# A change to a kernel

A Trainium2 kernel in raw Bass. Each change is traced through the code before it is run; then its result is given, and at the end why.

## The inputs

From the reference program:

~~~python
D_MODEL = 2048
BATCH = 1
SEQ = 256
DEPTH = 1
HEAD_DIM = 128
NSA_HEADS = 8
NSA_KV_HEADS = 2
CMP_LEN = 32
CMP_STRIDE = 16
CMP_HIDDEN = 2 * HEAD_DIM
SEL_BLOCK = 64
SEL_TOP_N = 16
NSA_WINDOW = 512
NSA_Q_CHUNK = 64
SWA_HEADS = 8
SWA_KV_HEADS = 2
SWA_WINDOW = 128
MOBA_HEADS = 8
MOBA_KV_HEADS = 2
MOBA_BLOCK = 256
MOBA_TOP_K = 3
MOBA_Q_CHUNK = 16
BAND_BLOCK = 128
N_BUCKETS = 32
BUCKET_MAX_DIST = 128
TOTAL_HEADS = NSA_HEADS + SWA_HEADS + MOBA_HEADS
N_BRANCHES = 3
MIX_WIDTH = NSA_HEADS * HEAD_DIM
D_FF = 4 * D_MODEL
RMS_EPS = 1e-6
NEG_INF = -1e30
FORCE_SCORE = 1e30
TINY = 1e-30
SPLIT_POINTS = tuple(int(v) for v in np.cumsum(SPLIT_SIZES)[:-1])
D_IN = sum(SPLIT_SIZES)
DEPTH_2 = 2
CHUNK = 64
Q_BLOCK = 128
NORM_EPS = 1e-6
A_HEADS = 8
A_HEAD_DIM = 128
IDX_HEADS = 16
IDX_DIM = 64
TOPK_MAX = 256
POOL_WINDOWS = (2, 4, 8, 16)
POOL_GROUP = 256
POOL_WIDTH = POOL_GROUP * len(POOL_WINDOWS)
C_HEADS = 8
Q_LORA = 512
KV_LORA = 256
QK_NOPE = 128
QK_ROPE = 64
def setup_inputs(seed=0):
    out = dict(first_inputs(seed))
    for name, value in second_inputs(seed + 1).items():
        if name != "x":
            out[name + "_2"] = value
    return out
def setup_inputs(seed=0):
    import zlib
    import numpy as np
    out = dict(_drawn_inputs(seed))
    spreads = {}
    factors = {'swa_sinks': 4.01,
     'norm_mix': 3.519,
     'q_norm_g_2': 8.0,
     'kv_norm_g_2': 4.335,
     'lru_ba_2': 200.0,
     'lru_bx_2': 153.408,
     'lru_conv_b_2': 64.0,
     'lru_wa_2': 35.768,
     'lru_lambda_2': 26.432,
     'lru_conv_w_2': 8.0,
     'lru_wx_2': 8.0}
    for name, (base, spread) in spreads.items():
        noise = np.random.default_rng([zlib.crc32(name.encode()), seed]).standard_normal(out[name].shape)
        drawn = base * np.exp(spread * noise) if base else spread * noise
        out[name] = jnp.asarray(drawn.astype(out[name].dtype))
    for name, factor in factors.items():
        out[name] = (out[name] * factor).astype(out[name].dtype)
    return out
~~~

## The kernel

This version passes the check below. Parts that the changes do not touch are left out, as marked.

~~~python
from contextlib import ExitStack
import numpy as np
import concourse.bass as bass
from concourse import mybir
F32 = mybir.dt.float32
F32R = mybir.dt.float32r
I32 = mybir.dt.int32
ALU = mybir.AluOpType
ACT = mybir.ActivationFunctionType
AX = mybir.AxisListType.X
P = 128
TOK = 256
D = 2048
KT = D // P
# ... lines 15 to 18 left out
RING = 8
SPLIT = 4
CHUNK = 1024
A_TAIL = 268
AB_TAIL = 368
BW = 512
NCH = 8
# ... lines 26 to 31 left out
BC_COLS = 1536
# ... lines 33 to 70 left out
    k1, k0 = np.arange(256)[None, :], np.arange(128)[None, :]
# ... lines 72 to 85 left out
def build_program(nc, d):
    with ExitStack() as ctx:
        def sb(name, shape, dt=F32):
            return ctx.enter_context(nc.sbuf_tensor(name, shape, dt))
        def sem(name):
            return ctx.enter_context(nc.semaphore(name))
        xres = sb("xres", [P, 2, D])
        rows_guard = [nc.sbuf_tensor("l_rows", [P, 2, KT * TOK], F32), nc.sbuf_tensor("m_rows", [P, 2, KT * TOK], F32)]
# ... lines 94 to 100 stand in the diff
        raw_guard.__exit__(None, None, None)
        w_lo = sb("w_lo", [P, RING, CHUNK], F32R)
        w_hi = sb("w_hi", [P, RING, CHUNK], F32R)
        ident = sb("ident_sb", [P, P])
# ... lines 105 to 111 left out
        main = sb("main", [P, 11136])
        ps = ctx.enter_context(nc.psum_tensor("ps", [P, 8, 512], F32))
        scr = nc.dram_tensor("bias_rows", [24, BIAS_ROWS, 384], F32, kind="Internal").ap()
        def view(tensor, off, *dims):
            n = int(np.prod(dims))
            v = tensor[:, off:off + n]
            if len(dims) == 2:
                v = v.rearrange("p (a b) -> p a b", a=dims[0])
            if len(dims) == 3:
                v = v.rearrange("p (a b c) -> p a b c", a=dims[0], b=dims[1])
            return v
        raw_in = [sem(f"raw_in{i}") for i in range(RING)]
        hi_done, lo_done, chunk_used = sem("hi_done"), sem("lo_done"), sem("chunk_used")
        acc_free = sem("acc_free")
        rows_ready = sem("rows_ready")
        tp_done, thi_done, lhs_ready = sem("tp_done"), sem("thi_done"), sem("lhs_ready")
# ... lines 128 to 132 left out
        cw_ready, cmp_gelu, cmp_pe, cmp_done = sem("cw_ready"), sem("cmp_gelu"), sem("cmp_pe"), sem("cmp_done")
        merged = sem("merged")
        dve_seq, squares_done, pool_seq = sem("dve_seq"), sem("squares_done"), sem("pool_seq")
        stat_v, stat_a = sem("stat_v"), sem("stat_a")
        tt_done, half_out, x_rows, xt_pe, xt_hi, xt_lo, norm_v = [sem(n) for n in (
            "tt_done", "half_out", "x_rows", "xt_pe", "xt_hi", "xt_lo", "norm_v")]
        post_v, post_a, next_v, next_a = [sem(n) for n in ("post_v", "post_a", "next_v", "next_a")]
        at_t, at_qk, at_s, at_l, at_mx, at_e, at_r, at_p = [sem("at_" + n) for n in ("t", "qk", "s", "l", "mx", "e", "r", "p")]
        at_pt, at_ptc, at_pv, at_pvg, at_ohi, at_o = [sem("at_" + n) for n in ("pt", "ptc", "pv", "pvg", "ohi", "o")]
        out_st = sem("out_st")
        pool_pe, pool_dve, pool_act, lru_pe, conv_ready = [sem(n) for n in ("pool_pe", "pool_dve", "pool_act", "lru_pe", "conv_ready")]
        sp_v, sp_a = sem("sp_v"), sem("sp_a")
# ... lines 145 to 153 stand in the diff
        at_sum = [st[:, 46 + 2 * j:48 + 2 * j] for j in range(3)]
        at_den = [st[:, 52 + 2 * j:54 + 2 * j] for j in range(3)]
# ... lines 156 to 159 left out
        tp4 = ps[:, 4:6, :].rearrange("p a (b c) -> p (a b) c", b=2)
        def acc(par, w=BW):
            return ps[:, 2 * par:2 * par + 2, 0:w]
# ... lines 163 to 181 left out
        nsink = st[:, 96:104]
        TA = {"qk": qk, "pp": pp, "pt": pt, "nsink": nsink, "bt": (2, 3), "bs": (4, 5), "bp": (6,), "bo": (7,)}
# ... lines 184 to 190 stand in the diff
        oh_cmp = late[:, 408:920]
        m_rev = late[0:24, 920:1304]
# ... lines 193 to 200 left out
        def wait(eng, s, v):
            if not isinstance(v, int) or v > 0:
                eng.wait_ge(s, v)
# ... lines 204 to 207 left out
        def load_block(sp, q, w, row0, col, width=BW, nch=NCH, k0=0, kt=2):
            for c in range(nch):
                rows = w[row0 + P * kt * c:row0 + P * kt * (c + 1), :]
# ... lines 211 to 223 left out
        def split_lo(dve, q, ks):
            for k in ks:
                n = width(q, k)
                dve.wait_ge(hi_done, 8 * q + k + 1)
                if n == 0:
                    dve.wait_ge(lo_done, 8 * q + k)
                    dve.sem_inc(lo_done, 1)
                    continue
                nc.vector.tensor_tensor(w_lo[:, k % RING, 0:n], raw[:, k % RING, 0:n], w_hi[:, k % RING, 0:n].bitcast(F32),
                                        ALU.subtract).then_inc(lo_done, 1)
        def mm_chunk(pe, q, k, lhs, kts, out, first, last, w=BW):
            pe.wait_ge(lo_done, 8 * q + k + 1)
            hi = w_hi[:, k % RING, 0:len(kts) * w].rearrange("p (a b) -> p a b", b=w)
            lo = w_lo[:, k % RING, 0:len(kts) * w].rearrange("p (a b) -> p a b", b=w)
            for j, kt in enumerate(kts):
                for tt in range(2):
                    xh = lhs[0][:, kt, tt * P:(tt + 1) * P]
                    xl = lhs[1][:, kt, tt * P:(tt + 1) * P]
                    o = out[:, tt, :]
                    nc.tensor.matmul(o, xh, hi[:, j, :], start=first and j == 0, stop=False)
                    nc.tensor.matmul(o, xh, lo[:, j, :], start=False, stop=False)
                    m = nc.tensor.matmul(o, xl, hi[:, j, :], start=False, stop=last and j == len(kts) - 1)
            m.then_inc(chunk_used, 1)
        def x_bank(i, j):
            return ps[:, 4 + 2 * (i % 2) + j // 2, P * (j % 2):P * (j % 2 + 1)]
        def mm_half(pe, q, k, lhs, kts, out, tt, first, last, w=BW):
            pe.wait_ge(lo_done, 8 * q + k + 1)
            hi = w_hi[:, k % RING, 0:len(kts) * w].rearrange("p (a b) -> p a b", b=w)
            lo = w_lo[:, k % RING, 0:len(kts) * w].rearrange("p (a b) -> p a b", b=w)
            o = out[:, tt, :]
            for j, kt in enumerate(kts):
                xh = lhs[0][:, kt, tt * P:(tt + 1) * P]
                xl = lhs[1][:, kt, tt * P:(tt + 1) * P]
                nc.tensor.matmul(o, xh, hi[:, j, :], start=first and j == 0, stop=False)
# ... lines 258 to 263 stand in the diff
            m = mm_half(pe, q, k, lhs, kts, out, 0, first, last, w)
            if last:
# ... lines 266 to 268 left out
            mm_half(pe, q, k, lhs, kts, out, 1, first, last, w).then_inc(chunk_used, 1)
        def mm_block(pe, q, u, par, lhs, k0=0, nch=NCH, kt0=0, w=BW, hook=None, need=None, turns=None,
                     hook_at=1, each=None, turn_at=1, rows=False):
            if turns is not None:
                turns(0)
            wait(pe, acc_free, u - 1)
            for c in range(nch):
                if turns is not None:
                    if c % 2 == 0:
                        pe.wait_ge(lhs_half, HALVES.index(need[1]) + c // 2 + 1)
                    else:
                        pe.wait_ge(lhs_ready, need[1] + c // 2 + 1)
                    if c % 2 == turn_at and c < 6:
                        turns(c // 2 + 1)
                elif need is not None and c % 2 == 0:
                    pe.wait_ge(need[0], need[1] + c // 2 + 1)
                kts = (kt0 + 2 * c, kt0 + 2 * c + 1)
                if rows and c == nch - 1:
                    mm_rows(pe, q, k0 + c, lhs, kts, acc(par, w), False, True, w)
                else:
                    mm_chunk(pe, q, k0 + c, lhs, kts, acc(par, w), c == 0, c == nch - 1, w)
                if c == hook_at and hook is not None:
                    hook()
                if each is not None:
                    each(c)
        def turn(pe, t, rows, ready, n=4):
            pe.wait_ge(*ready)
            wait(pe, lhs_ready, t)
            for j in range(n):
                for tt in range(2):
                    m = nc.tensor.transpose(tp4[:, j, tt * P:(tt + 1) * P], rows[:, tt, j * P:(j + 1) * P], ident[:])
            m.then_inc(tp_done, 1)
        def turn_hi(act, t, dst, gain=None, n=4):
            act.wait_ge(tp_done, t + 1)
            if gain is None:
                i = nc.scalar.activation(dst[0], tp4, ACT.Copy)
            else:
                for j in range(n):
                    i = nc.scalar.activation(dst[0][:, j, :], tp4[:, j, :], ACT.Copy, scale=gain[:, j:j + 1])
                    if j == 1 and n == 4:
                        i.then_inc(thi_half, 1)
            i.then_inc(thi_done, 1)
        def turn_lo(dve, t, dst, gain=None, n=4):
            if gain is None or n < 4:
                dve.wait_ge(thi_done, t + 1)
            if gain is None:
                i = nc.vector.tensor_tensor(dst[1], tp4, dst[0].bitcast(F32), ALU.subtract)
            else:
                for j in range(n):
                    if n == 4 and j == 0:
                        dve.wait_ge(thi_half, HALVES.index(t) + 1)
                    if n == 4 and j == 2:
                        dve.wait_ge(thi_done, t + 1)
                    i = nc.vector.scalar_tensor_tensor(dst[1][:, j, :], tp4[:, j, :], gain[:, j:j + 1],
                                                       dst[0][:, j, :].bitcast(F32), ALU.mult, ALU.subtract)
                    if n == 4 and j == 1:
                        i.then_inc(lhs_half, 1)
            i.then_inc(lhs_ready, 1)
        def tiles(lhs, kt):
            return (lhs[0][:, kt:kt + 4, :], lhs[1][:, kt:kt + 4, :])
        def gains(name, layer=0):
            a = PACK[name] + 16 * layer
            return pk[:, a:a + 16]
        class Unit:
            def __init__(self, q, k, v, bias, out, qt, kt, scale=SM, new_q=True, new_k=True, gate=None, sink=None,
                         first=True, last=True, w=(256, 128), rope=None):
# ... lines 335 to 442 left out
        def dve_attend(dve, us, n0, g0, T, chain, between=None):
# ... lines 444 to 510 left out
        relu_h = [late[:, 3328 + 384 * j:3712 + 384 * j] for j in range(2)]
        sel_mask, lim = main[:, 4176:4560], main[:, 4560:4944]
        ki2, kiT = view(main, 10400, 2, P), main[:, 10656:10912]
# ... lines 514 to 519 stand in the diff
        gpost_mix = late[:, 0:D]
        junk = [late[:, 2944 + BW * j:2944 + BW * (j + 1)] for j in range(2)]
        zc = view(main, 0, 2, CD_X)
# ... lines 523 to 532 left out
        pos_i, pos_f, freq_sb = sb("pos_i", [P, 2], I32), main[:, 10688:10690], main[:, 10690:10722]
        ang, revs, cosv, sinv, half = [view(main, 10368 + 64 * j, 2, 32) for j in range(5)]
        rq1, rq2 = view(late, 3072, 2, 8, 32), view(late, 3584, 2, 8, 32)
# ... lines 536 to 542 stand in the diff
        N_B, N_C, N_END = len(ua), len(ua) + 8, len(ua) + 16
        E_B = turned_by(ua, len(ua) - 1)
        E_C, E_D, E_L = E_B + 8, E_B + 16, E_B + 24
        G_B, G_C, G_END = 8, 16, 24
        N_SMALL = 13
# ... lines 548 to 554 stand in the diff
                   [zab[:, tt, 2048 + HD * h:2048 + HD * (h + 1)] for tt in range(2)], sel_mask, (mh[0][:, h, :], mh[1][:, h, :]),
                   TD["qk"][h % 2][:, 0:TOK], TD["qk"][h % 2][:, TOK:2 * TOK])
              for h in range(HEADS)]
# ... lines 558 to 568 left out
        AB_BLOCKS = [(AB_KI + AB_TAIL * j, AB_TAIL) for j in range(3)] + [(AB_QI + BW * j, BW) for j in range(2)]
# ... lines 570 to 574 left out
        A_BLOCKS = ((1024, BW), (0, BW), (512, BW), (1536, BW), (2048, A_TAIL), (2048 + A_TAIL, A_TAIL))
# ... lines 576 to 589 left out
        AMID_A, AMID_B, AMID_C = (4, 1, 32), (36, 1, 48), (4, 2, 28)
        OUT_ORDER = [(b, 1) for b in (1, 2, 3)] + [(0, 1), (0, 0)] + [(b, 0) for b in (1, 2, 3)]
        OUT_PARTS, OUT_ENDS = 12, (20, 24, 28, 32)
# ... lines 593 to 768 left out
        def _(pe):
# ... lines 770 to 852 left out
            def merge_chunks(c0, c1):
                for c in range(c0, c1):
                    n, k = c // 12, c % 12
                    j = k if k < 8 else k - 8
                    rows, kts = lh if k < 8 else mh, (2 * j, 2 * j + 1)
# ... lines 858 to 878 left out
            for n in range(4):
                q, u = Q_M + 12 + 3 * (n // 2), U_M + 16 + 2 * n
                hook = None
                if n > 0:
                    def hook(n=n):
                        turn(pe, T_MIX + n - 1, mix[n - 1], (merged, 5 + n))
# ... lines 885 to 888 left out
            for b in range(4):
                def hook(b=b):
                    if b == 0:
# ... lines 892 to 922 stand in the diff
                if b == 1:
                    pe.wait_ge(pool_dve, 2)
                pw = raw[:, b, :].rearrange("p (k c) -> p k c", k=4)
                for j in range(4):
# ... lines 927 to 931 left out
                    if (b, j) == (0, 0):
                        m.then_inc(chunk_used, 2)
# ... lines 934 to 1010 left out
            def last_chunks(s, q, k, kt0, out, first):
                for i in range(4):
                    kt = kt0 + 2 * i
                    m = mm_half(pe, q, k + i, mh, (kt, kt + 1), out, 0, first and i == 0, i == 3)
                m.then_inc(tt_done, 1)
                for i in range(4):
                    kt = kt0 + 2 * i
                    m = mm_half(pe, q, k + i, mh, (kt, kt + 1), out, 1, first and i == 0, i == 3)
                    m.then_inc(chunk_used, 1)
                    if s < 3 and i > 1:
                        turn_half(s, i - 2)
            def first_block(s, q, k, out):
                def turned(c, tt):
                    pe.wait_ge(xt_lo, 16 * s + 2 * X_TURNS.index((c // 2, tt)) + c % 2 + 1)
                for c in range(4):
                    turned(c, 0)
                    mm_half(pe, q, k + c, lh, (2 * c, 2 * c + 1), out, 0, c == 0, False)
                    if c > 1:
                        turn_half(s, c)
                for c in range(4):
                    turned(c, 1)
                    m = mm_half(pe, q, k + c, lh, (2 * c, 2 * c + 1), out, 1, c == 0, False)
                    m.then_inc(chunk_used, 1)
                    turn_half(s, 4 + c)
# ... lines 1035 to 1071 stand in the diff
                    pe.wait_ge(squares_done, 64)
                else:
                    pe.wait_ge(lru_a, n)
                if n == 2:
                    pe.wait_ge(lo_done, 8 * Q_CD + CD_W + 2)
                pe.wait_ge(lru_v, 1 + h)
                pe.wait_ge(raw_in[(CD_W + x) % RING], 16 * (Q_CD + (CD_W + x) // RING + 1))
# ... lines 1079 to 1119 left out
            for c in range(4):
# ... lines 1121 to 1123 left out
                if c == 1:
                    turn(pe, T_CD + 7, zx[:, :, 0:BW], (acc_free, U_Y1 + 1))
            pe.wait_ge(lhs_ready, T_CD + 7)
            pe.wait_ge(acc_free, U_KU + 3)
# ... lines 1128 to 1134 stand in the diff
            def squares(rows, col, sums):
                for tt in range(2):
                    wait(act, squares_done, aseq[0] - 1)
                    aseq[0] += 1
                    i = nc.scalar.activation(ps[:, 6 + tt, 0:rows.shape[2]], rows[:, tt, :], ACT.Square,
                                             accum_out=sums[:, tt, col:col + 1]).then_inc(squares_done, 1)
            def square(row, total):
                wait(act, squares_done, aseq[0] - 1)
                aseq[0] += 1
                nc.scalar.activation(junk[aseq[0] % 2], row, ACT.Square, scale=float(D) ** -0.5,
# ... lines 1145 to 1148 left out
            def root(k, out, mean):
                act.wait_ge(stat_v, 2 * k + 1)
                nc.scalar.activation(out, mean, ACT.Sqrt).then_inc(stat_a, 1)
            def scaled(b, u, used, dst, scale, par, w=BW, func=ACT.Copy, row0=None):
                act.wait_ge(*((chunk_used, used) if row0 is None else (row0_pe, row0)))
                for tt in range(2):
                    if tt == 1 and row0 is not None:
                        act.wait_ge(chunk_used, used)
                    i = nc.scalar.activation(dst(tt), acc(par, w)[:, tt, :], func, scale=scale[:, tt:tt + 1])
                    if tt == 0 and row0 is not None:
                        i.then_inc(row0_free, 1)
                i.then_inc(acc_free, 1)
# ... lines 1161 to 1207 left out
            def bc_amid(plan, i):
                done, before = amid(plan, i - 1), amid(plan, i - 2)
# ... lines 1210 to 1222 left out
            def merge_amid(i):
                done, before = amid(AMID_C, i - 1), amid(AMID_C, i - 2) if i > 0 else 0
# ... lines 1225 to 1243 left out
            for n in range(4):
                gate_unit(Q_M + 12 + 3 * (n // 2), n % 2, U_M + 16 + 2 * n)
                turn_hi(act, T_MIX + n, tiles(mh, 4 * n))
            for b in range(4):
                split_hi(act, Q_O + b, range(6, 12))
                act.wait_ge(acc_free, U_O + b + 1)
                squares(xres[:, :, BW * b:BW * (b + 1)], b, ssp)
                split_hi(act, Q_O + b, (12, 13))
# ... lines 1252 to 1264 stand in the diff
                        act.wait_ge(acc_free, u + 5 + b)
# ... lines 1266 to 1276 stand in the diff
            def pool_in(b):
                act.wait_ge(pool_seq, 1)
                act.wait_ge(tp_done, T_PU + b + 1)
                wait(act, pool_pe, b)
                nc.scalar.activation(pu[:, :, PAD:], tp4, ACT.Copy).then_inc(thi_done, 1)
            def pool_hi(b):
                act.wait_ge(pool_dve, 2 + 3 * b)
                nc.scalar.activation(mh[0][:, 8 + 4 * b:12 + 4 * b, :], pb[:, :, PAD:], ACT.Copy).then_inc(pool_act, 1)
            def index_step(p):
                if p == 0:
                    act.wait_ge(ix_t, 1)
                    nc.scalar.activation(kiT, ps[:, 5, 0:TOK], ACT.Copy).then_inc(ix_q, 1)
# ... lines 1289 to 1346 left out
            def x_hi(s, i, gain):
                b, tt = X_TURNS[i]
                act.wait_ge(xt_pe, 8 * s + i + 1)
                for j in range(4):
                    k = 4 * b + j
                    m = nc.scalar.activation(lh[0][:, k, P * tt:P * (tt + 1)], x_bank(i, j), ACT.Copy,
                                             scale=gain[:, k:k + 1])
# ... lines 1354 to 1376 left out
            def ffn(s, q, o, u, t, c0, layer):
                act.wait_ge(gain_in, 16 * (4 + 4 * layer))
                for g in range(2):
# ... lines 1380 to 1405 stand in the diff
                                nc.scalar.activation(mh[0][:, 4 * j:4 * j + 4, :], cg, ACT.Copy).then_inc(hid_hi, 1)
                    for b in range(4):
# ... lines 1408 to 1515 left out
        def _(dve):
            seq = [0]
            def chain(i):
                seq[0] += 1
                i.then_inc(dve_seq, 1)
                dve.wait_ge(dve_seq, seq[0])
# ... lines 1522 to 1611 left out
            def merge_amid(i):
                done, before = amid(AMID_C, i - 1), amid(AMID_C, i - 2) if i > 0 else 0
# ... lines 1614 to 1623 left out
            def branch_unit(q, e, u, dst, merges=None):
# ... lines 1625 to 1627 left out
                if merges is not None:
                    wait(dve, merged, merges)
                nc.vector.tensor_tensor(dst, sg, acc(1), ALU.mult).then_inc(acc_free, 1)
# ... lines 1631 to 1634 left out
            for n in range(4):
                branch_unit(Q_M + 12 + 3 * (n // 2), n % 2, U_M + 16 + 2 * n + 1, ybuf, merges=5 + n)
                turn_lo(dve, T_MIX + n, tiles(mh, 4 * n))
            def add_x(q, u, b):
# ... lines 1639 to 1645 stand in the diff
                split_lo(dve, Q_O + b, (12, 13))
                if b == 3:
# ... lines 1648 to 1669 stand in the diff
            chain(nc.vector.tensor_reduce(ST["tmp0"], ssp2, AX, ALU.add))
            dve.wait_ge(stat_v, 6)
            chain(nc.vector.tensor_tensor(ST["tmp1"], ST["rstd"], ST["rstd"], ALU.mult))
            chain(nc.vector.tensor_tensor(ST["tmp0"], ST["tmp0"], ST["tmp1"], ALU.mult))
            nc.vector.tensor_scalar(ST["mean2"], ST["tmp0"], 1.0 / D, EPS, ALU.mult, ALU.add).then_inc(stat_v, 1)
            dve.wait_ge(stat_a, 4)
            chain(nc.vector.reciprocal(ST["rstd2"], ST["root2"]))
            nc.vector.tensor_tensor(ST["rstd12"], ST["rstd"], ST["rstd2"], ALU.mult).then_inc(stat_v, 1)
            split_lo(dve, Q_AB, range(6, 14))
            dve.wait_ge(tp_done, T_X1 + 4)
            for tt in range(2):
                nc.vector.tensor_scalar(xres[:, tt, :], xres[:, tt, :], ST["rstd"][:, tt:tt + 1], None, ALU.mult)
# ... lines 1682 to 1773 left out
            def store_m(used, u, par, b, add):
                dve.wait_ge(chunk_used, used)
                dve.wait_ge(acc_free, u)
                o = macc[:, :, BW * b:BW * (b + 1)]
                if add:
                    i = nc.vector.tensor_tensor(o, acc(par), o, ALU.add)
                else:
                    i = nc.vector.tensor_copy(o, acc(par))
                i.then_inc(acc_free, 1)
# ... lines 1783 to 1854 left out
            def mixer_out(q, o, u, r, us, n, g, parts):
                def out_amid(i):
                    done = amid(AMID_OUT, i - 1)
                    if i > 0 and done % 4 == 0 and done > amid(AMID_OUT, i - 2):
                        n, to = done // 4 - 1, parts[done // 4 - 1]
# ... lines 1860 to 1871 left out
                for b, end in enumerate(OUT_ENDS[:3]):
                    to = end + SPLIT + b // 2 * 2
                    split_lo(dve, q, range(o + at, o + to))
                    at = to
                    dve.wait_ge(chunk_used, 8 * q + o + end)
                    dve.wait_ge(acc_free, u + 3 + b)
                    to, a = macc[:, :, BW * b:BW * (b + 1)], acc((3 + b) % 2)
                    if b == 0:
                        nc.vector.tensor_copy(to, a).then_inc(acc_free, 1)
                    else:
# ... lines 1882 to 1908 stand in the diff
                                dve.wait_ge(hid_hi, n)
                                nc.vector.tensor_tensor(mh[1][:, 4 * j:4 * j + 4, :], cg, mh[0][:, 4 * j:4 * j + 4, :].bitcast(F32),
                                                        ALU.subtract).then_inc(hid_ready, 1)
                    for b in range(4):
                        x = q + 12 * g + 8 + b
# ... lines 1914 to 1920 stand in the diff
            seam(0, Q_F0, O2, 2, U_ABO + 6, 0, parts_d[2], gpost_mix, gains("ffn_pre"))
            ffn(Q_F0, O2, U_F0, T_F0, 0, 0)
# ... lines 1923 to 2089 left out
~~~

## The check

Each version is built for the chip and then run in the instruction-level simulator with its race detector on. The run must end, and the outputs must be finite and agree with the reference within bounds. A version can fail by a data race, a semaphore race, a deadlock, NaN or inf, wrong values, a read of memory that it has not written, or a refusal by the build. The simulator fills memory that was never written with NaN and refuses most reads of bytes that still belong to an earlier tile. The race detector takes semaphore waits and drains, with what follows from them, as order. Queue order serves between TensorE's matmuls and transposes, except in the row-tile case below; on another engine it does not order a compute instruction's write after an earlier compute instruction's read, whatever the distance. It also counts as data races, when nothing orders them, two engines on one PSUM bank and 32-partition quadrant, reads included; two matmuls from different row tiles of one tiling mode into one bank and quadrant; and two Pool instructions in which different Q7 cores both read or both write the same 16 partitions, the cores being counted from each operand's start partition. A wait on an engine's compute instruction covers its earlier compute instructions. Most reads of SBUF or PSUM bytes last written under another tensor's name are refused, padding included.

## Change 1, to the kernel above

~~~diff
--- before.py
+++ after.py
@@ -94,7 +94,8 @@
         l_rows, m_rows = [g.__enter__() for g in rows_guard]
         for g in reversed(rows_guard):
             g.__exit__(None, None, None)
-        lh = (sb("l_hi", [P, KT, TOK], F32R), sb("l_lo", [P, KT, TOK], F32R))
+        l_both = sb("l_both", [P, 2, KT, TOK], F32R)
+        lh = (l_both[:, 0], l_both[:, 1])
         mh = (sb("m_hi", [P, KT, TOK], F32R), sb("m_lo", [P, KT, TOK], F32R))
         raw_guard = nc.sbuf_tensor("raw", [P, RING, CHUNK], F32)
         raw = raw_guard.__enter__()
@@ -145,9 +146,12 @@
         ix_rows, ix_t, ix_q, ix_s, ix_r, ix_d = [sem("ix_" + n) for n in ("rows", "t", "q", "s", "r", "d")]
         conv_a, conv_m, hid_hi, hid_ready = [sem(n) for n in ("conv_a", "conv_m", "hid_hi", "hid_ready")]
         aux_in, lru_v, lru_a, rope_v, rope_a = [sem(n) for n in ("aux_in", "lru_v", "lru_a", "rope_v", "rope_a")]
+        mlp_a, mlp_hi, mlp_lo = sem("mlp_a"), sem("mlp_hi"), sem("mlp_lo")
+        rb_v, rb_pe, rb_a, z_a, z_v, conv_z, conv_d = [sem(n) for n in ("rb_v", "rb_pe", "rb_a", "z_a", "z_v", "conv_z", "conv_d")]
         row0_pe, row0_free = [sem(n) for n in ("row0_pe", "row0_free")]
         ST = {n: st[:, 2 * i:2 * i + 2] for i, n in enumerate(
             ("mean", "root", "rstd", "mean2", "root2", "rstd2", "rstd12", "rq", "rkv", "tmp0", "tmp1", "tmp2"))}
+        rstd_sq = ST["rq"]
         ssp = st[:, 24:32].rearrange("p (a b) -> p a b", a=2)
         ssp2 = st[:, 32:40].rearrange("p (a b) -> p a b", a=2)
         at_nmx = [st[:, 40 + 2 * j:42 + 2 * j] for j in range(3)]
@@ -184,7 +188,7 @@
         mix = [view(main, 1024 * n, 2, BW) for n in range(4)]
         sg = view(main, 4096, 2, BW)
         ybuf = view(main, 5120, 2, BW)
-        hid = view(main, 6144, 2, BW)
+        hid = view(main, 6144, 4, TOK)
         gwide = late[:, 0:D]
         rel_sb = late[0:32, 0:24]
         oh_rev = late[0:32, 24:408]
@@ -258,6 +262,25 @@
                 nc.tensor.matmul(o, xh, lo[:, j, :], start=False, stop=False)
                 m = nc.tensor.matmul(o, xl, hi[:, j, :], start=False, stop=last and j == len(kts) - 1)
             return m
+        def mm_turned(pe, q, k, kts, banks, first, last):
+            pe.wait_ge(lo_done, 8 * q + k + 1)
+            hi = w_hi[:, k % RING, :].rearrange("p (a b) -> p a b", b=BW)
+            lo = w_lo[:, k % RING, :].rearrange("p (a b) -> p a b", b=BW)
+            for j, kt in enumerate(kts):
+                for t, bk in enumerate(banks):
+                    o = ps[:, bk, :].rearrange("p (a b) -> p a b", a=2)
+                    cols = slice(P * t, P * (t + 1))
+                    nc.tensor.matmul(o, hi[:, j, cols], l_both[:, :, kt, :], start=first and j == 0, stop=False)
+                    m = nc.tensor.matmul(o[:, 0, :], lo[:, j, cols], lh[0][:, kt, :], start=False, stop=last and j == len(kts) - 1)
+            m.then_inc(chunk_used, 1)
+        def turned_block(pe, q, u, banks, k0=0, need=None, hook=None):
+            wait(pe, acc_free, u - 1)
+            for c in range(NCH):
+                if need is not None and c % 2 == 0:
+                    pe.wait_ge(need[0], need[1] + c // 2 + 1)
+                mm_turned(pe, q, k0 + c, (2 * c, 2 * c + 1), banks, c == 0, c == NCH - 1)
+                if hook is not None:
+                    hook(c)
         def mm_rows(pe, q, k, lhs, kts, out, first, last, w=BW, free=None):
             if free is not None:
                 pe.wait_ge(row0_free, free[0])
@@ -514,6 +537,11 @@
         wi_s, top1, top0 = main[:, 10912:10944], main[:, 10944:10952], main[:, 10952:10960]
         macc = view(main, 0, 2, D)
         hid2 = view(main, 4096, 2, BW)
+        z4, z4_banks = view(main, 4096, 4, TOK), view(main, 4096, 2, 2, TOK)
+        rb, rbc = view(main, 9472, 2, P), main[:, 9728:9984]
+        EVEN, ODD = (0, 1, 4, 5), (2, 3, 6, 7)
+        by_pair = ps[:, :, :].rearrange("p (g h e) c -> p g h e c", g=2, h=2)
+        FFN_ACC = (0, 2, 3, 1)
         cg, cv = view(main, 5120, 4, TOK), view(main, 6144, 4, TOK)
         fcw, fcb = view(main, 7168, 3, 64), main[:, 7360:7424]
         gpost_ffn = main[:, 7424:7424 + D]
@@ -536,7 +564,7 @@
         wi = d["w_in"]
         Q_B, Q_C, Q_M, Q_O, Q_MLP = 8, 11, 14, 32, 36
         U_B, U_C, U_M, U_O, U_MLP = 6, 9, 12, 36, 40
-        T_CMP, T_MIX, T_O, T_MLP = 4, 5, 9, 13
+        T_CMP, T_MIX, T_O = 4, 5, 9
         ua = units_a()
         ub = units_bc(zB, mh, 8, True)
         uc = units_bc(zC, cx, 0, False)
@@ -548,7 +576,8 @@
         O2, O4, O6 = 2, 4, 6
         Q_AB, Q_ABO, Q_F0, Q_CD, Q_CDO, Q_F1 = 68, 79, 83, 107, 114, 118
         U_AB, U_ABO, U_F0, U_CD, U_CDO, U_F1 = 72, 83, 90, 114, 127, 134
-        T_X1, T_PU, T_F0, T_CD, T_F1 = 29, 33, 35, 51, 59
+        T_X1, T_PU, T_F0, T_CD, T_F1 = 13, 17, 19, 20, 28
+        O_ACC = (0, 1, 0, 3)
         def conv_tiles(g, j, val):
             return (FF2 * val + D * g + BW * j) // P
         ud = [Unit([zab[:, tt, HD * h:HD * (h + 1)] for tt in range(2)], [zab[:, tt, 1024 + HD * h:1024 + HD * (h + 1)] for tt in range(2)],
@@ -892,31 +921,27 @@
                         turn(pe, T_MIX + 3, mix[3], (merged, 9))
                     else:
                         turn(pe, T_O + b - 1, xres[:, :, BW * (b - 1):BW * b], (acc_free, U_O + b))
-                mm_block(pe, Q_O + b, U_O + b, b % 2, mh, need=(lhs_ready, T_MIX) if b == 0 else None, hook=hook)
-            def mlp_group(q, u, t, r, first=False, last=False):
+                mm_block(pe, Q_O + b, U_O + b, O_ACC[b], mh, need=(lhs_ready, T_MIX) if b == 0 else None, hook=hook)
+            def mlp_group(q, u, r, first=False, last=False):
                 for b in range(4):
                     hook = None
-                    if b > 0:
-                        def hook(b=b):
-                            turn(pe, t + b - 1, hid, (rows_ready, r + b))
-                    elif first:
-                        def hook():
-                            turn(pe, T_O + 3, xres[:, :, 3 * BW:4 * BW], (acc_free, U_O + 4))
-                    mm_block(pe, q + b, u + b, b % 2, lh, need=(lhs_ready, T_O) if first and b == 0 else None, hook=hook)
+                    if first and b == 0:
+                        def hook(c):
+                            if c == 1:
+                                turn(pe, T_O + 3, xres[:, :, 3 * BW:4 * BW], (acc_free, U_O + 4))
+                    turned_block(pe, q + b, u + b, range(4) if b % 2 == 0 else range(4, 8), hook=hook,
+                                 need=(lhs_ready, T_O) if first and b == 0 else None)
                 for b in range(4):
                     hook = None
-                    if b == 0:
-                        def hook():
-                            turn(pe, t + 3, hid, (rows_ready, r + 4))
-                    elif last:
+                    if last and b > 0:
                         def hook(b=b):
-                            turn(pe, t + 3 + b, xres[:, :, BW * (b - 1):BW * b], (merged, 9 + b))
-                    mm_block(pe, q + 4 + b, u + 4 + b, b % 2, mh, need=(lhs_ready, t) if b == 0 else None, hook=hook,
-                             hook_at=3 if last and b > 0 else 1)
-            mlp_group(Q_MLP, U_MLP, T_MLP, 0, first=True)
+                            turn(pe, T_X1 + b - 1, xres[:, :, BW * (b - 1):BW * b], (merged, 9 + b))
+                    mm_block(pe, q + 4 + b, u + 4 + b, O_ACC[b] if last else b, mh, need=(mlp_lo, r + 1) if b == 0 else None,
+                             hook=hook, hook_at=3)
+            mlp_group(Q_MLP, U_MLP, 0, first=True)
             with pe.Fori(1, 3) as g:
-                mlp_group(Q_MLP + 8 * g, U_MLP + 8 * g, T_MLP + 4 * g, 4 * g)
-            mlp_group(Q_MLP + 24, U_MLP + 24, T_MLP + 12, 12, last=True)
+                mlp_group(Q_MLP + 8 * g, U_MLP + 8 * g, 4 * g)
+            mlp_group(Q_MLP + 24, U_MLP + 24, 12, last=True)
             def pool_product(b):
                 pe.wait_ge(pool_dve, 1 + 3 * b)
                 pe.wait_ge(raw_in[b], 16 * (Q_AB + AB_POOL + 1))
@@ -1035,37 +1060,41 @@
                 for c in range(4, NCH):
                     turned(c, 1)
                     mm_chunk(pe, q, k + c, lh, (2 * c, 2 * c + 1), out, False, c == NCH - 1)
-            def ffn(s, q, o, u, t, h):
+            def ffn(s, q, o, u, t, h, layer):
+                def first_turn(c):
+                    if c == 1:
+                        turn(pe, t, hid2, (acc_free, u + 1))
+                    if c == 5:
+                        pe.wait_ge(rb_v, layer + 1)
+                        for tt in range(2):
+                            m = nc.tensor.transpose(ps[:, 0, P * tt:P * (tt + 1)], rb[:, tt, :], ident[:])
+                        m.then_inc(rb_pe, 1)
                 for g in range(2):
-                    def pair(j, first=False):
-                        def before():
-                            turn(pe, t + 8 * g + 2 * j - 1, hid2, (acc_free, u + 12 * g + 2 * j))
-                        def mine():
-                            turn(pe, t + 8 * g + 2 * j, hid2, (acc_free, u + 12 * g + 2 * j + 1))
-                        par = 0 if u % 2 == 0 else 1
-                        if first and g == 0:
-                            first_block(s, q, o, acc(par))
-                        else:
-                            mm_block(pe, q + 12 * g + 2 * j, u + 12 * g + 2 * j, par, lh, k0=o, hook=None if first else before)
-                        mm_block(pe, q + 12 * g + 2 * j + 1, u + 12 * g + 2 * j + 1, 1 if u % 2 == 0 else 0, lh, k0=o, hook=mine)
-                    pair(0, first=True)
+                    def pair(j):
+                        turned_block(pe, q + 12 * g + 2 * j, u + 12 * g + 2 * j, EVEN, k0=o)
+                        turned_block(pe, q + 12 * g + 2 * j + 1, u + 12 * g + 2 * j + 1, ODD, k0=o)
+                    if g == 0:
+                        first_block(s, q, o, acc(0))
+                        turned_block(pe, q + 1, u + 1, ODD, k0=o, hook=first_turn)
+                        pe.wait_ge(lhs_ready, t + 1)
+                        pe.wait_ge(rb_a, layer + 1)
+                    else:
+                        pair(0)
                     with pe.Fori(1, 4) as j:
                         pair(j)
                     for b in range(4):
-                        def last():
-                            turn(pe, t + 8 * g + 7, hid2, (acc_free, u + 12 * g + 8))
                         if g == 1 and b == 3:
                             pe.wait_ge(acc_free, u + 22)
                             for c in range(4):
-                                mm_chunk(pe, q + 23, o + c, mh, (2 * c, 2 * c + 1), acc((u + 3) % 2), c == 0, False)
-                            last_chunks(s + 1, q + 23, o + 4, 8, acc((u + 3) % 2), False)
+                                mm_chunk(pe, q + 23, o + c, mh, (2 * c, 2 * c + 1), acc(1), c == 0, False)
+                            last_chunks(s + 1, q + 23, o + 4, 8, acc(1), False)
                             continue
-                        mm_block(pe, q + 12 * g + 8 + b, u + 12 * g + 8 + b, (u + b) % 2, mh, k0=o,
-                                 need=(hid_ready, h + 4 * g) if b == 0 else None, hook=last if b == 0 else None)
+                        mm_block(pe, q + 12 * g + 8 + b, u + 12 * g + 8 + b, FFN_ACC[b], mh, k0=o,
+                                 need=(hid_ready, h + 4 * g) if b == 0 else None)
             pe.wait_ge(pool_dve, 6)
             mixer_out(Q_ABO, O2, U_ABO, R_AB, ud, N_D, E_D, G_D)
             last_chunks(0, Q_ABO, O2 + OUT_ENDS[2], 0, acc(0), True)
-            ffn(0, Q_F0, O2, U_F0, T_F0, 0)
+            ffn(0, Q_F0, O2, U_F0, T_F0, 0, 0)
             def lru_round(n):
                 h, x = n // 2, n % 2
                 if n == 0:
@@ -1128,7 +1157,7 @@
             pe.wait_ge(squares_done, 68)
             mixer_out(Q_CDO, O6, U_CDO, R_CD, um, N_L, E_L, G_L)
             last_chunks(2, Q_CDO, O6 + OUT_ENDS[2], 0, acc(0), True)
-            ffn(2, Q_F1, O6, U_F1, T_F1, 8)
+            ffn(2, Q_F1, O6, U_F1, T_F1, 8, 1)
         @block.scalar
         def _(act):
             aseq = [0]
@@ -1252,13 +1281,15 @@
                 turn_hi(act, T_O + b, tiles(lh, 4 * b), gains("norm_mlp")[:, 4 * b:4 * b + 4])
             root(1, ST["root"], ST["mean"])
             act.wait_ge(stat_v, 4)
-            def mlp_group(q, u, t, last=False):
+            def mlp_group(q, u, r, last=False):
                 for b in range(4):
                     split_hi(act, q + b, range(6, 12))
-                    wait(act, tp_done, t + b)
-                    scaled(b, u + b, 8 * (q + b) + 8, lambda tt: hid[:, tt, :], ST["rstd"], b % 2, func=ACT.Relu)
+                    act.wait_ge(chunk_used, 8 * (q + b) + 8)
+                    act.wait_ge(mlp_lo, r + b + 1)
+                    nc.scalar.activation(hid, ps[:, 4 * (b % 2):4 * (b % 2) + 4, TOK:2 * TOK], ACT.Copy).then_inc(mlp_a, 1)
                     split_hi(act, q + b, (12, 13))
-                    turn_hi(act, t + b, tiles(mh, 4 * b))
+                    act.wait_ge(rows_ready, r + b + 1)
+                    nc.scalar.activation(mh[0][:, 4 * b:4 * b + 4, :], hid, ACT.Copy).then_inc(mlp_hi, 1)
                 for b in range(4):
                     split_hi(act, q + 4 + b, range(6, 12))
                     if last:
@@ -1266,11 +1297,11 @@
                         squares(xres[:, :, BW * b:BW * (b + 1)], b, ssp)
                     split_hi(act, q + 4 + b, (12, 13))
                     if last:
-                        turn_hi(act, t + 4 + b, tiles(lh, 4 * b), gains("mix_pre")[:, 4 * b:4 * b + 4])
+                        turn_hi(act, T_X1 + b, tiles(lh, 4 * b), gains("mix_pre")[:, 4 * b:4 * b + 4])
                         squares(xres[:, :, BW * b:BW * (b + 1)], b, ssp2)
             with act.Fori(0, 3) as g:
-                mlp_group(Q_MLP + 8 * g, U_MLP + 8 * g, T_MLP + 4 * g)
-            mlp_group(Q_MLP + 24, U_MLP + 24, T_MLP + 12, last=True)
+                mlp_group(Q_MLP + 8 * g, U_MLP + 8 * g, 4 * g)
+            mlp_group(Q_MLP + 24, U_MLP + 24, 12, last=True)
             root(2, ST["root"], ST["mean"])
             root(3, ST["root2"], ST["mean2"])
             act.wait_ge(stat_v, 8)
@@ -1380,26 +1411,34 @@
                     for j in range(4):
                         for val in range(2):
                             b = 12 * g + 2 * j + val
-                            tn = t + 8 * g + 2 * j + val
                             cn = c0 + 8 * g + 2 * j + val
                             split_hi(act, q + b, range(o + 8, o + 12))
                             if b == 0:
                                 act.wait_ge(norm_v, s + 1)
-                            wait(act, tp_done, tn)
-                            scaled(0, 0, 8 * (q + b) + o + 8, lambda tt: hid2[:, tt, :], ST["rstd"], (u + b) % 2)
+                                scaled(0, 0, 8 * q + o + 8, lambda tt: hid2[:, tt, :], ST["rstd"], 0)
+                            else:
+                                act.wait_ge(chunk_used, 8 * (q + b) + o + 8)
+                                act.wait_ge(conv_d, cn)
+                                nc.scalar.activation(z4_banks, by_pair[:, :, val, :, TOK:2 * TOK], ACT.Copy).then_inc(z_a, 1)
                             if val:
-                                act.wait_ge(lhs_ready, tn)
+                                act.wait_ge(conv_d, cn)
                                 nc.scalar.activation(cg, cg, ACT.Gelu_apprx_tanh).then_inc(conv_m, 1)
                             split_hi(act, q + b, (o + 12, o + 13))
-                            act.wait_ge(tp_done, tn + 1)
+                            if b == 0:
+                                act.wait_ge(tp_done, t + 1)
+                            else:
+                                act.wait_ge(z_v, cn - layer)
                             if not val:
                                 wait(act, hid_ready, 8 * layer + 4 * g + j)
-                            dst = cv if val else cg
+                            dst, z = cv if val else cg, tp4 if b == 0 else z4
                             for x in range(4):
                                 k = conv_tiles(g, j, val) + x
-                                i = nc.scalar.activation(dst[:, x, :], tp4[:, x, :], ACT.Identity, scale=fcw[:, 2, k:k + 1], bias=fcb[:, k:k + 1])
-                            i.then_inc(thi_done, 1)
+                                i = nc.scalar.activation(dst[:, x, :], z[:, x, :], ACT.Identity, scale=fcw[:, 2, k:k + 1], bias=fcb[:, k:k + 1])
+                            i.then_inc(thi_done if b == 0 else conv_z, 1)
                             split_hi(act, q + b, (o + 14, o + 15))
+                            if b == 0:
+                                act.wait_ge(rb_pe, layer + 1)
+                                nc.scalar.activation(rbc, ps[:, 0, 0:TOK], ACT.Copy).then_inc(rb_a, 1)
                             if val:
                                 n = (cn + 1) // 2
                                 act.wait_ge(conv_ready, n)
@@ -1639,7 +1678,7 @@
                 dve.wait_ge(chunk_used, 8 * q + 8)
                 dve.wait_ge(acc_free, u)
                 o = xres[:, :, BW * b:BW * (b + 1)]
-                nc.vector.tensor_tensor(o, acc(b % 2), o, ALU.add).then_inc(acc_free, 1)
+                nc.vector.tensor_tensor(o, acc(O_ACC[b]), o, ALU.add).then_inc(acc_free, 1)
             for b in range(4):
                 split_lo(dve, Q_O + b, range(6, 12))
                 add_x(Q_O + b, U_O + b, b)
@@ -1648,22 +1687,36 @@
                     mean_square(16, ST["mean"], ssp)
                 turn_lo(dve, T_O + b, tiles(lh, 4 * b), gains("norm_mlp")[:, 4 * b:4 * b + 4])
             inverse(1, ST["rstd"], ST["root"])
-            def mlp_group(q, u, t, last=False):
+            dve.wait_ge(stat_v, 4)
+            chain(nc.vector.tensor_tensor(rstd_sq, ST["rstd"], ST["rstd"], ALU.mult))
+            dve.sem_inc(mlp_lo, 1)
+            def mlp_group(q, u, r, last=False):
                 for b in range(4):
                     split_lo(dve, q + b, range(6, 12))
+                    dve.wait_ge(mlp_a, r + b + 1)
+                    dve.wait_ge(acc_free, u + b)
+                    nc.vector.tensor_tensor(hid, ps[:, 4 * (b % 2):4 * (b % 2) + 4, 0:TOK], hid, ALU.add).then_inc(acc_free, 1)
                     dve.wait_ge(acc_free, u + b + 1)
-                    nc.vector.tensor_tensor(hid, hid, hid, ALU.mult).then_inc(rows_ready, 1)
+                    nc.vector.scalar_tensor_tensor(hid, hid, 0.0, hid, ALU.max, ALU.mult).then_inc(rows_ready, 1)
                     split_lo(dve, q + b, (12, 13))
-                    turn_lo(dve, t + b, tiles(mh, 4 * b))
+                    dve.wait_ge(mlp_hi, r + b + 1)
+                    nc.vector.tensor_tensor(mh[1][:, 4 * b:4 * b + 4, :], hid, mh[0][:, 4 * b:4 * b + 4, :].bitcast(F32),
+                                            ALU.subtract).then_inc(mlp_lo, 1)
                 for b in range(4):
                     split_lo(dve, q + 4 + b, range(6, 12))
-                    add_x(q + 4 + b, u + 4 + b, b)
+                    dve.wait_ge(chunk_used, 8 * (q + 4 + b) + 8)
+                    dve.wait_ge(acc_free, u + 4 + b)
+                    a = acc(O_ACC[b] if last else b)
+                    for tt in range(2):
+                        o = xres[:, tt, BW * b:BW * (b + 1)]
+                        i = nc.vector.scalar_tensor_tensor(o, a[:, tt, :], rstd_sq[:, tt:tt + 1], o, ALU.mult, ALU.add)
+                    i.then_inc(acc_free, 1)
                     split_lo(dve, q + 4 + b, (12, 13))
                     if last:
-                        turn_lo(dve, t + 4 + b, tiles(lh, 4 * b), gains("mix_pre")[:, 4 * b:4 * b + 4])
+                        turn_lo(dve, T_X1 + b, tiles(lh, 4 * b), gains("mix_pre")[:, 4 * b:4 * b + 4])
             with dve.Fori(0, 3) as g:
-                mlp_group(Q_MLP + 8 * g, U_MLP + 8 * g, T_MLP + 4 * g)
-            mlp_group(Q_MLP + 24, U_MLP + 24, T_MLP + 12, last=True)
+                mlp_group(Q_MLP + 8 * g, U_MLP + 8 * g, 4 * g)
+            mlp_group(Q_MLP + 24, U_MLP + 24, 12, last=True)
             mean_square(32, ST["mean"], ssp)
             inverse(2, ST["rstd"], ST["root"])
             dve.wait_ge(squares_done, 32)
@@ -1882,27 +1935,42 @@
                         nc.vector.tensor_tensor(to, a, parts[b - 1], ALU.add).then_inc(acc_free, 1)
             def ffn(q, o, u, t, c0, layer):
                 dve.wait_ge(gain_in, 16 * (4 + 4 * layer))
+                dve.wait_ge(norm_v, 2 * layer + 1)
+                for tt in range(2):
+                    i = nc.vector.tensor_copy(rb[:, tt, :], ST["rstd"][:, tt:tt + 1].to_broadcast([P, P]))
+                i.then_inc(rb_v, 1)
                 for g in range(2):
                     for j in range(4):
                         for val in range(2):
                             b = 12 * g + 2 * j + val
-                            tn, cn = t + 8 * g + 2 * j + val, c0 + 8 * g + 2 * j + val
-                            split_lo(dve, q + b, range(o + 8, o + 14))
-                            dst = cv if val else cg
-                            dve.wait_ge(thi_done, tn + 1)
+                            cn = c0 + 8 * g + 2 * j + val
+                            split_lo(dve, q + b, range(o + 8, o + 12))
+                            if b > 0:
+                                dve.wait_ge(z_a, cn - layer)
+                                dve.wait_ge(acc_free, u + b)
+                                nc.vector.tensor_tensor(z4_banks, by_pair[:, :, val, :, 0:TOK], z4_banks, ALU.add).then_inc(acc_free, 1)
+                                dve.wait_ge(acc_free, u + b + 1)
+                                dve.wait_ge(rb_a, layer + 1)
+                                nc.vector.tensor_tensor(z4, z4, rbc.unsqueeze(1).to_broadcast([P, 4, TOK]), ALU.mult).then_inc(z_v, 1)
+                            split_lo(dve, q + b, (o + 12, o + 13))
+                            dst, z = cv if val else cg, tp4 if b == 0 else z4
+                            dve.wait_ge(*((thi_done, t + 1) if b == 0 else (conv_z, cn - layer)))
                             for n in (1, 2):
                                 for x in range(4):
                                     k = conv_tiles(g, j, val) + x
-                                    i = nc.vector.scalar_tensor_tensor(dst[:, x, n:], tp4[:, x, 0:TOK - n], fcw[:, 2 - n, k:k + 1],
+                                    i = nc.vector.scalar_tensor_tensor(dst[:, x, n:], z[:, x, 0:TOK - n], fcw[:, 2 - n, k:k + 1],
                                                                        dst[:, x, n:], ALU.mult, ALU.add)
                                 if n == 1:
                                     i.then_inc(conv_a, 1)
                                     dve.wait_ge(conv_a, cn + 1)
-                            i.then_inc(lhs_ready, 1)
+                            i.then_inc(conv_d, 1)
+                            if b == 0:
+                                dve.wait_ge(conv_d, cn + 1)
+                                dve.sem_inc(lhs_ready, 1)
                             if val:
                                 n = (cn + 1) // 2
                                 dve.wait_ge(conv_m, n)
-                                dve.wait_ge(lhs_ready, tn + 1)
+                                dve.wait_ge(conv_d, cn + 1)
                                 nc.vector.tensor_tensor(cg, cg, cv, ALU.mult).then_inc(conv_ready, 1)
                             split_lo(dve, q + b, (o + 14, o + 15))
                             if val:
@@ -1914,7 +1982,7 @@
                         if g == 1 and b == 3:
                             continue
                         split_lo(dve, x, range(o + 8, o + 12))
-                        store_m(8 * x + o + 8, u + 12 * g + 8 + b, (u + b) % 2, b, g == 1)
+                        store_m(8 * x + o + 8, u + 12 * g + 8 + b, FFN_ACC[b], b, g == 1)
                         split_lo(dve, x, range(o + 12, o + 16))
             macc3 = macc[:, :, 3 * BW:4 * BW]
             mixer_out(Q_ABO, O2, U_ABO, R_AB, ud, N_D, G_D, parts_d)
~~~

### Trace

1. Hunks in order.
- `lh` becomes two slices of one tensor `l_both` [P,2,16,256].
- Semaphores `mlp_a/hi/lo`, `rb_*`, `z_*`, `conv_z`, `conv_d` are added; `rstd_sq` aliases `ST["rq"]`.
- `hid` becomes [P,4,256] over the same bytes.
- `mm_turned`/`turned_block` are new: weights stationary, four banks each, hi+lo in columns 0:256 and 256:512.
- Views `z4`, `z4_banks`, `rb`, `rbc`, `by_pair`, and `EVEN`, `ODD`, `FFN_ACC` are added.
- Turn indices `T_*` are renumbered; `O_ACC = (0, 1, 0, 3)`.
- PE: the O blocks move from `b % 2` to `O_ACC[b]`; the MLP and FFN up-projections use `turned_block`, the down-projections new accumulators.
- ACT and DVE: matching evacuation, square and conv code; `add_x` reads `acc(O_ACC[b])`.

2. `l_both`: 2*16*256*4 = 32 KiB per partition, the same as the two tensors it replaces. The moving operand `l_both[:, :, kt, :]` is 2*256 = 512 columns into one 2 KiB bank, which is the limit of one matmul, so it fits. `lh[0][:, kt, ...]` still indexes [P,16,256].

3. `mm_turned` accumulation: `start` at the first chunk's j == 0 covers the whole bank (512 columns). The second matmul, with `start=False`, adds lo weights times hi rows into columns 0:256. Columns 256:512 hold hi weights times lo rows. Adding the halves gives the three products. Each bank gets one start per block, so no other group's bits are cleared.

4. MLP semaphores. `dve.sem_inc(mlp_lo, 1)` gives 1 before the group; ACT waits `mlp_lo >= r + b + 1`, so b=0, r=0 needs 1, and b=1 needs 2, after DVE's first subtract. PE's down block needs `(mlp_lo, r + 1)` plus c//2+1: 2, 3, 4, 5 for chunks 0, 2, 4, 6. The last group, r=12, needs 14 to 17, and 1+16 = 17 are produced. No cycle shows here. `hid` is rewritten by ACT only after `mlp_lo` r+b+1, by which time DVE's subtract has read it.

5. `by_pair` with (g h e) = (2,2,2): val 0 gives banks 0, 1, 4, 5 = `EVEN`; val 1 gives 2, 3, 6, 7 = `ODD`. Tiles and banks agree with `z4_banks`. In `first_turn`, `turn` at c == 1 waits `acc_free` u+1, so `acc(0)` has been evacuated before `rb` is transposed into bank 0 at c == 5. PE then waits `rb_a` before `EVEN` is reused.

6. The O phase banks. `acc(par)` is `ps[:, 2 * par:2 * par + 2, 0:w]`, so `O_ACC` yields banks 0-1, 2-3, 0-1, 6-7 for b = 0..3. Previously `b % 2` never left banks 0-3. Banks 4-5 are `tp4`. Who else uses 6-7? On ACT, `squares` writes `ps[:, 6 + tt, 0:rows.shape[2]]`, that is all 512 columns of banks 6 and 7, and the diff leaves that line alone. The O loop on ACT still calls `squares(xres[:, :, BW * b:BW * (b + 1)], b, ssp)` for each b. Is every such write ordered against block 3's matmuls?

7. PE, b = 3: `wait(pe, acc_free, u - 1)` with u = U_O+3 = 39 waits for 38 = U_O+2. Chunk c then waits `lo_done >= 8*(Q_O+3) + c + 1`. At c == 1, after that chunk's matmuls, the hook `turn(pe, T_O + 2, ..., (acc_free, U_O + 3))` waits 39 and `lhs_ready >= T_O+2`.

8. ACT, b = 1: `squares(1)` precedes the b = 2 call `split_hi(act, Q_O + 2, range(6, 12))`. That call covers k = 6, 7 of block 2 and k = 8..11, which are chunks 0..3 of block 3. DVE's `split_lo` waits `hi_done` and PE waits `lo_done`, so `squares(1)` is ordered before block 3's first matmul. This pair closes.

9. ACT, b = 2: order on the queue is the split of block 3's chunks 0..3, then `act.wait_ge(acc_free, U_O + b + 1)` = 39, then `squares(2)` into banks 6-7, then `split_hi(act, Q_O + b, (12, 13))`. DVE, b = 2: `split_lo(dve, Q_O + b, range(6, 12))` comes before `add_x`, whose `acc_free` increment gives 39. So `lo_done` for block 3's chunks 0..3 is posted before `squares(2)` is released.

10. Can PE wait for `squares(2)` some other way before chunks 0..3? The 38 wait is earlier. `lhs_ready >= T_O+2` in the hook is met by `turn_lo(T_O+1)`, which follows ACT's work of b = 1 only. `acc_free` 39 is what releases `squares(2)` itself. Only chunks 4 and 5, split after `squares(2)`, come after it. Does ACT wait for PE? `squares` waits on `squares_done`, its own engine, and nothing makes ACT wait for block 3's chunks 0..3.

11. Hence PE's matmuls of block 3, chunks 0..3, into banks 6 and 7 and ACT's `squares(2)` writes to the same banks on all 128 partitions have no order. After `acc_free` 39, PE goes through eight transposes to chunks 2 and 3 while ACT starts its two squares. The Trainium skill's PSUM page says that any two engines on one bank and quadrant at once collide, with no arbitration by the hardware. The bytes are shared too: a square that lands between chunks would be accumulated onto by chunk 4, which has `start=False`, and `add_x` of b = 3 would add that into `xres`.

12. The same shape recurs in the last MLP group: `O_ACC[b] if last else b` puts block 3 in banks 6-7, while ACT's b = 2 iteration writes them with `squares(..., ssp)` and, after `turn_hi`, `squares(..., ssp2)`. This comes later than the O phase.

13. Remaining places. In the non-last groups, blocks 2 and 3 use banks 4-7, and no squares run there. `squares(3)` of the O phase precedes the split of Q_MLP+1's chunks 0..3, which happens in the first MLP iteration, so turned block 1 in banks 4-7 follows it. `turn_hi` and `turn_lo` of T_O+3 read `tp4` before that split as well. In the FFN, `conv_d` counts one per b: ACT waits cn before rewriting `z4`, which is DVE's previous finish. Block 0 of each layer is taken out of `z_a`, `z_v` and `conv_z` by `cn - layer`: for layer 0, b=1 has cn=1 and waits `z_a >= 1`, its own first increment. Nothing earlier than the O phase shows a fault.

14. Forecast: the fault met first lies in the O phase, where `O_ACC[3] = 3` puts an accumulator on the banks that `squares` uses for discarded output. The missing order does not depend on the schedule, so a detector that works from waits should report it, ahead of any comparison of outputs. Wrong values would follow from the same overlap, but later. A data race on PSUM banks 6-7 is expected.

Verdict before the run: it fails with a data race (chance of passing: 4 in 100).

### Result

The version failed with a data race.

~~~text
PsumBankConflict: PSUM bank conflict (core 0): Activation WRITE(ps) and the earlier PE WRITE(ps) both use PSUM bank 6, partitions 0-31, and nothing orders them: the earlier instruction is PE instruction #3840 and engine Activation is only synchronized with PE instructions through #3819.
Prior Instruction I-7306 :  PE Matmult out=[dt.float32@ps_set+3072:[[4096, 128], [1, 512]]] in=[dt.float32r@w_hi_set+1536:[[8192, 128], [1, 512]], dt.float32r@m_lo_set+768:[[4096, 128], [1, 128]]] start_tensor_calc=False stop_tensor_calc=False tile_size=(128, 128) tile_position=(0, 0) 
Current Instruction I-19206 : ACT Activation wait:S[squares_done]>=11 out=[dt.float32@ps_set+3072:[[4096, 128], [1, 512]], dt.float32@stats_set+26:[[128, 128], [1, 1]]] in=[dt.float32@xres_set+1024:[[4096, 128], [1, 512]], 0, 1, 0] func=ActivationFunctionType.Square  update:S[squares_done]++1
~~~

## Trying a fix

Steps 6 to 11 found this fault. PE #3840, `start_tensor_calc=False` on `ps_set+3072` (bank 6), belongs to O block 3 under `O_ACC[3] = 3`; the Activation is `squares(2)`, `squares_done>=11`, synchronized only through PE #3819. Step 12's last MLP group repeats it. Banks 2-3 are free of both, but the first `turned_block` then needs `acc_free` 40.

~~~diff
--- before.py
+++ after.py
@@ -578,5 +578,5 @@
         U_AB, U_ABO, U_F0, U_CD, U_CDO, U_F1 = 72, 83, 90, 114, 127, 134
         T_X1, T_PU, T_F0, T_CD, T_F1 = 13, 17, 19, 20, 28
-        O_ACC = (0, 1, 0, 3)
+        O_ACC = (0, 1, 0, 1)
         def conv_tiles(g, j, val):
             return (FF2 * val + D * g + BW * j) // P
@@ -939,4 +939,5 @@
                     mm_block(pe, q + 4 + b, u + 4 + b, O_ACC[b] if last else b, mh, need=(mlp_lo, r + 1) if b == 0 else None,
                              hook=hook, hook_at=3)
+            pe.wait_ge(acc_free, U_MLP)
             mlp_group(Q_MLP, U_MLP, 0, first=True)
             with pe.Fori(1, 3) as g:
~~~

Block 3 of both phases moves to banks 2-3, away from `squares`, and starts after block 1 is evacuated. The new wait for 40 covers O block 3 before the first turned block takes banks 0-3; DVE splits that block's chunks 0..3 before `add_x(3)`, and neither these splits nor `add_x(3)` needs PE work behind the new wait, so no cycle arises. The blocks after the MLP again follow an accumulator in banks 2-3, as before the change. The remaining risk is a later fault in the FFN, where many lines are left out. Chance of passing: 77 in 100.

The patched version passed the check.

In the run the detector reported no unordered pair and the new wait did not deadlock; the patched version was not run on a chip. The code of the blocks that follow the MLP is left out, so for their banks the try rests on that run. It cures the fault. It gives up the separate banks of block 3, and with them any overlap of `add_x` for b = 3 with the first turned block's chunks 0 and 1, which the hook's wait for 40 did not hold. No run tested the wait alone.

## Why change 1 failed

The trace and the try name the fault rightly. The deciding rule, no two engines on one PSUM bank and quadrant without order, is in the check's description and the Trainium skill's PSUM page. Before the change `b % 2` kept these accumulators in banks 0 to 3. By that page an actual overlap on a chip raises `PSUM_COLLISION` with data lost, and a square landing between chunks would corrupt the sum.

The trace in hindsight. The forecast of the trace was right, and steps 9 to 11 decided it. One detail of step 10 is too narrow: not only chunks 4 and 5 but also chunks 6 and 7, split in the b = 3 call `split_hi(act, Q_O + b, range(6, 12))`, come after `squares(2)`; chunks 0 to 3 stay unordered, so the conclusion holds. Recounted: `U_O` + 3 = 39, the early wait 38, the `mlp_lo` needs 2 to 5 and 14 to 17 of 17 produced, and 32 KiB for `l_both` all hold. Step 12's last MLP group was not reached by the failing run; the patched version keeps its block 3 in banks 2 and 3 too, through the same `O_ACC`, and passed.

To carry over. When an accumulator is moved to other PSUM banks, list every other engine's reads and writes of those banks, discarded outputs included. For each that shares a 32-partition quadrant with the new block, find what orders it against all of the block's matmuls. The first chunks may start well before the previous block is evacuated.
